# A change to a kernel

A Trainium2 kernel in raw Bass. Each change is traced through the code before it is run; then its result is given, and at the end why.

## The inputs

From the reference program:

~~~python
D_MODEL = 1024
BATCH = 1
SEQ = 512
DEPTH = 1
CONV_CH = D_MODEL
CONV_WIDTH = 31
N_HEADS = 16
HEAD_DIM = 64
ATTN_DIM = N_HEADS * HEAD_DIM
DILATION_GROUPS = ((128, 1), (512, 4), (2048, 16))
ATTN_BLOCK = 128
D_FF = 2816
FFN_CONV_WIDTH = 3
EPS = 1e-6
SPLITS = (2 * CONV_CH, 2 * CONV_CH + ATTN_DIM, 2 * CONV_CH + 2 * ATTN_DIM, 2 * CONV_CH + 3 * ATTN_DIM)
IN_COLS = 2 * CONV_CH + 3 * ATTN_DIM + 2 * D_MODEL
DEPTH_2 = 2
CHUNK = 64
Q_BLOCK = 128
N_MIXERS = 3
HEAD_DIM_2 = D_MODEL // N_HEADS
INNER = N_HEADS * HEAD_DIM_2
IDX_HEADS = 8
IDX_DIM = 64
TOPK_MAX = 256
DIFF_HEADS = N_HEADS // 2
DIFF_DIM = HEAD_DIM_2
ROPE_THETA = 10000.0
LN_EPS = 1e-5
RMS_EPS = 1e-5
ALPHA = (2.0 * DEPTH_2) ** 0.25
BETA = (8.0 * DEPTH_2) ** -0.25
A_IN = 4 * INNER + IDX_HEADS * IDX_DIM + IDX_HEADS + IDX_DIM
B_IN = 4 * INNER
C_IN = 4 * INNER
_drawn_inputs = setup_inputs
def setup_inputs(seed=0):
    out = dict(first_inputs(seed))
    for name, value in second_inputs(seed + 1).items():
        if name != "x":
            out[name + "_2"] = value
    return out
def setup_inputs(seed=0):
    import zlib
    import numpy as np
    out = dict(_drawn_inputs(seed))
    spreads = {}
    factors = {'gate_b': 8.0, 'conv_b': 3.847, 'q_norm_g': 3.914, 'k_norm_g': 3.407, 'ffn_conv_b': 3.867}
    for name, (base, spread) in spreads.items():
        noise = np.random.default_rng([zlib.crc32(name.encode()), seed]).standard_normal(out[name].shape)
        drawn = base * np.exp(spread * noise) if base else spread * noise
        out[name] = __import__('jax').numpy.asarray(drawn.astype(out[name].dtype))
    for name, factor in factors.items():
        out[name] = (out[name] * factor).astype(out[name].dtype)
    return out
~~~

## The kernel

This version passes the check below. Parts that the changes do not touch are left out, as marked.

~~~python
from contextlib import ExitStack
import concourse.bass as bass
import numpy as np
from concourse import mybir
F32 = mybir.dt.float32
F32R = mybir.dt.float32r
ALU = mybir.AluOpType
ACT = mybir.ActivationFunctionType
AX = mybir.AxisListType
P = 128
SEQ = 512
TT = SEQ // P
D = 1024
KT = D // P
HEADS = 16
HD = 64
PAIRS = HEADS // 2
CW = 31
FF = 2816
FT = FF // P
FCW = 3
IH = 8
TOPK = 128
CHUNK = 64
EPS = 1e-6
# ... lines 26 to 28 left out
SLOTS = 4
BIG = 1e30
# ... lines 31 to 46 stand in the diff
    ("up", 2 * FT), ("down", FT), ("idx", 5), ("q2", 8), ("kv2", 16), ("g2", 8), ("out_a", 8),
    ("qk_b", 2), ("v_b", 8), ("stick", 3 * PAIRS - 2), ("out_b", 8),
]
SLAB0, _n = {}, 0
for _name, _count in PHASES:
    SLAB0[_name] = _n
    _n += _count
SLABS = _n
# ... lines 55 to 61 stand in the diff
for _name, _count in TILES:
# ... lines 63 to 68 stand in the diff
for _name, _turned, _after in [("n1", 1, None), ("mix", 0, "gates"), ("n2", 1, "w_out"),
                               ("n3", 1, "up"), ("n4", 1, "g2")]:
# ... lines 71 to 75 left out
A_FILL = [[4, 2, 0, 2]] + 2 * [[2, 2, 0, 2], [2, 2, 0, 2], [1, 1, 0, 2]] + [[1, 1, 0, 2]] + [[2, 2]]
B_FILL = [[3, 1, 0, 2]] + (PAIRS - 2) * [[1, 1, 0, 2]] + [[1, 1, 0, 0]]
# ... lines 78 to 84 left out
A_QUARTERS, A_SLABS = quarters(A_FILL, 0)
B_QUARTERS, B_SLABS = quarters(B_FILL, 0)
# ... lines 87 to 95 left out
OUT_B_BANKS = (0, 1, 2, 3), (4, 5, 6, 7)
# ... lines 97 to 101 left out
CONSTS = dict(ident=P, ones=P, dist=SEQ, nlnw=SEQ, slopes=HEADS, chunk=P, nbig=2 * P,
# ... lines 103 to 111 left out
C_AT, C_W = columns(CONSTS)
S_AT, S_W = columns(SMALL)
def program(nc, x, wstream, consts, small, lnv, out):
    with ExitStack() as ctx:
        def fixed(name, shape, dt=F32):
            return ctx.enter_context(nc.sbuf_tensor(name, shape, dt))
        sems = {}
        def sem(name):
            if name not in sems:
                sems[name] = ctx.enter_context(nc.semaphore(name))
            return sems[name]
        PSUM = ctx.enter_context(nc.psum_tensor("PSUM", [P, 8, SEQ], F32))
        W_HI = fixed("W_HI", [P, SLOTS, SLAB], F32R)
        W_LO = fixed("W_LO", [P, SLOTS, SLAB], F32R)
        X_HI = fixed("X_HI", [P, KT, SEQ], F32R)
        X_LO = fixed("X_LO", [P, KT, SEQ], F32R)
        scope = ExitStack()
        def tmp(name, shape, dt=F32):
            return scope.enter_context(nc.sbuf_tensor(name, shape, dt))
        with nc.sbuf_tensor("O_HI", [P, TT, D], F32R) as O_HI:
            with nc.sbuf_tensor("O_LO", [P, TT, D], F32R) as O_LO:
                pass
        QKV = tmp("QKV", [P, 3, TT, D])
        with nc.sbuf_tensor("HEAD_BIAS", [P, 2, SEQ], F32) as HEAD_BIAS:
# ... lines 136 to 143 left out
        CONV_LO = conv.enter_context(nc.sbuf_tensor("CONV_LO", [P, KT, SEQ], F32R))
        conv.enter_context(nc.sbuf_tensor("pad", [P, KT, CW + 1], F32))
        CONV = conv.enter_context(nc.sbuf_tensor("CONV", [P, KT, SEQ], F32))
        CONV_ROOT = conv.enter_context(nc.sbuf_tensor("CONV_ROOT", [P, 2, SEQ], F32))
# ... lines 148 to 150 left out
        CONV_SQ = CONV_IN[:, :, 0:SEQ]
# ... lines 152 to 155 left out
        QK_HI = attention_buffer("QK_HI", [P, 2, 2, SEQ], F32R)
        QK_LO = attention_buffer("QK_LO", [P, 2, 2, SEQ], F32R)
# ... lines 158 to 166 left out
        GATE_TANH = attention_buffer("GATE_TANH", [P, 1, SEQ])
# ... lines 168 to 171 left out
        INDEX_Q = index_buffer("INDEX_Q", [P, TT, SEQ])
        INDEX_KW = index_buffer("INDEX_KW", [P, TT, IH + HD])
        INDEX_KW_T = index_buffer("INDEX_KW_T", [P, SEQ])
        INDEX_K = index_buffer("INDEX_K", [P, TT, P])
        INDEX_Q_T = index_buffer("INDEX_Q_T", [P, TT, SEQ])
        INDEX_K_T = index_buffer("INDEX_K_T", [P, SEQ])
# ... lines 178 to 184 left out
        def stick_buffer(name, shape, dt=F32):
            return stick.enter_context(nc.sbuf_tensor(name, shape, dt))
# ... lines 187 to 194 left out
        with nc.sbuf_tensor("NORM_GAINS", [P, 2, D], F32) as NORM_GAINS:
# ... lines 196 to 203 left out
        FFN_HI = ffn.enter_context(nc.sbuf_tensor("FFN_HI", [P, FT, SEQ], F32R))
        FFN_LO = ffn.enter_context(nc.sbuf_tensor("FFN_LO", [P, FT, SEQ], F32R))
        ffn.close()
        fixed("AREA", [P, AREA])
        GATE_A = fixed("GATE_A", [P, KT, SEQ])
        GATE_B = fixed("GATE_B", [P, KT, SEQ])
        CONST = fixed("CONST", [P, C_W])
        SMALLS = fixed("SMALLS", [P, S_W])
# ... lines 212 to 218 left out
        RESIDUAL = GATE_B[:, :, :].rearrange("p k s -> p (k s)").rearrange("p (t d) -> p t d", t=TT)
# ... lines 220 to 233 left out
        def pt_block(pt, h, qb):
            return pt[:, h, qb:4 * qb + 1:3, :]
        def pt_count(i, qb, h=1):
            return 6 * i + (1, 2, 3 + h, 5 + h)[qb]
# ... lines 238 to 243 stand in the diff
        tile_free = sem("tile_free")
        def cst(name):
            return CONST[:, C_AT[name]]
        def sml(name):
            return SMALLS[:, S_AT[name]]
        ident = cst("ident")
        st_q, st_k = qscale[:, 0:1], sml("kg")
        def need(eng, name, count):
            if not (isinstance(count, int) and count <= 0):
                eng.wait_ge(sem(name), count + CREDIT)
        def give(eng, *names):
            for name in names:
                eng.sem_inc(sem(name), CREDIT)
        def dup(ap, n):
            return ap.unsqueeze(2).to_broadcast([*ap.shape, n])
        def after(eng, name, count):
            if count > 0:
                eng.wait_ge(sem(name), count)
# ... lines 262 to 266 left out
        def _(sp):
            for t in range(TT):
                sp.dma_start(X_TOKENS[:, t, :], x[t * P:(t + 1) * P, :]).then_inc(x_in[t], 16)
# ... lines 270 to 276 stand in the diff
                    c = slice(n * D // parts, (n + 1) * D // parts)
                    sp.wait_ge(sem("normed"), TT + t + n + 1)
                    sp.dma_start(out[t * P:(t + 1) * P, c], RESIDUAL[:, t, c]).then_inc(sem("stored"), 16)
            sp.wait_ge(sem("stored"), 16 * (TT + 1))
        @block.gpsimd
        def _(pool):
            def remainder(n):
                r = n % SLOTS
                if n in ACT_NEGATED:
                    pool.wait_ge(sem("w_neg_act"), n - ACT_NEGATED.start + 1)
                else:
                    pool.wait_ge(w_hi_in[r], 16 * (n // SLOTS + 1))
                    pool.tensor_scalar(W_LO[:, r, :], W_HI[:, r, :].bitcast(F32), -1.0, 0.0, ALU.mult, ALU.add)\
                        .then_inc(w_neg, 1)
                    pool.wait_ge(w_neg, n + 1 if n < ACT_NEGATED.start else n + 1 - len(ACT_NEGATED))
# ... lines 292 to 301 stand in the diff
        def _(pe):
            def slab_ready(n):
# ... lines 304 to 315 left out
            def turn_scaled(scaled, free):
                for c in range(2):
                    if c:
                        pe.wait_ge(tile_free, free)
                    for t in range(TT):
                        if c == 0:
                            pe.wait_ge(sem("x_scaled"), scaled + t + 1)
                        for k in range(4 * c, 4 * c + 4):
                            mm = pe.transpose(PSUM[:, k, t * P:(t + 1) * P], X_TOKENS[:, t, k * P:(k + 1) * P], ident)
                            if t == TT - 1:
# ... lines 326 to 338 stand in the diff
                            pe.wait_ge(tile_free, t0 - upper if first else t0 + 4 * i + j - 3)
                        for k in range(KT):
                            w = slice(k * P, (k + 1) * P)
                            if first and j == 0:
                                ready(k)
                            mm = mm3(PSUM[:, bank, :], W_HI[:, s, w], W_LO[:, s, w], hi(k), lo(k),
                                     k == 0, k == KT - 1)
                        mm.then_inc(slab_done, 1)
                turn(0, True)
                for i in range(1, PHASE_SLABS[name] // 4):
                    turn(i, False)
            def t_half(bank, s0, kts, hi, lo, free, ready=None, tokens=None, aside=None, slabs=None):
                pe.wait_ge(tile_free, free)
                banks = bank if isinstance(bank, tuple) else range(bank, bank + TT)
                def products(n, t):
                    s = (s0 + n) % SLOTS
                    for kk in range(2):
                        k = 2 * n + kk
                        if ready and t == 0:
                            ready(k)
                        a, w = slice(t * P, (t + 1) * P), slice(kk * SEQ, (kk + 1) * SEQ)
                        lh, ll = (hi[:, t, o_part(k)], lo[:, t, o_part(k)]) if hi is O_HI else (hi[:, k, a], lo[:, k, a])
                        mm = mm3(PSUM[:, banks[t], :], lh, ll, W_HI[:, s, w], W_LO[:, s, w], k == 0, k == kts - 1)
                    return mm
                def slab(n):
                    s = (s0 + n) % SLOTS
                    slab_ready(s0 + n)
                    for kk in range(2):
                        k = 2 * n + kk
                        if ready:
                            ready(k)
                        for t in range(TT):
                            a, w = slice(t * P, (t + 1) * P), slice(kk * SEQ, (kk + 1) * SEQ)
                            lh, ll = (hi[:, t, o_part(k)], lo[:, t, o_part(k)]) if hi is O_HI else (hi[:, k, a], lo[:, k, a])
# ... lines 373 to 380 stand in the diff
                        for n in (kts // 2 - 2, kts // 2 - 1):
                            if t == 0:
                                slab_ready(s0 + n)
                            mm = products(n, t)
                            if t == TT - 1:
                                mm.then_inc(slab_done, 1)
                        if t < TT - 1:
                            mm.then_inc(sem(tokens), 1)
            def t_phase(name, ready=None, kts=KT, hi=X_HI, lo=X_LO, first_bank=0, ahead=0, tokens=None, aside=None):
# ... lines 390 to 401 stand in the diff
                    slab_ready(s0 + n)
                    pe.wait_ge(tile_free, free)
                for k in range(2 * part, 2 * part + 2):
                    w = slice(k * P, (k + 1) * P)
                    mm = mm3(PSUM[:, bank, :], W_HI[:, s, w], W_LO[:, s, w], X_HI[:, k, :], X_LO[:, k, :],
# ... lines 407 to 422 stand in the diff
                    if q == 0:
                        after(pe, f"{a}_qk_lo", 2 * i + 2)
# ... lines 425 to 432 left out
                def turn_p(i, q):
                    after(pe, f"{a}_exp", 8 * i + 2 * q + 2)
                    for h in range(2):
# ... lines 436 to 443 stand in the diff
                            after(pe, f"{a}_pt_lo", pt_count(i, 2, h))
                        at = h * (q + 1) * P if q < 2 else 0
# ... lines 446 to 448 left out
                        if q > 1 or h == 1:
                            mm.then_inc(sem(f"{a}_pturned"), 1)
# ... lines 451 to 457 stand in the diff
                    for q in range(TT):
                        mm = pe.transpose(PSUM[:, out_bank(a, i)[0], q * P:(q + 1) * P], INVERSE[:, o_part(q)], ident)
                    mm.then_inc(sem(f"{a}_iturned"), 1)
                def values(i):
# ... lines 462 to 464 left out
                    for h in range(2):
                        for kb in range(TT):
                            r = slice(4 * kb, 3 * kb + 4)
                            for part in (PT_HI, PT_LO):
                                mm = pe.matmul(PSUM[:, out_bank(a, i)[h], kb * P:], ATT_V[:, kb, h, :],
# ... lines 470 to 480 stand in the diff
                pe.wait_ge(tile_free, t0)
                for i in range(PAIRS):
# ... lines 483 to 507 left out
            def attention_out(last_scores, last_values, fill):
                s0, t0 = SLAB0["attn_out"], TILE0["attn_out"]
                def part(n, ks):
                    s = (s0 + n) % SLOTS
                    for k in ks:
                        w = slice(k * P, (k + 1) * P)
                        pe.wait_ge(sem("a_ol"), k + 1)
                        mm = mm3(PSUM[:, n, :], W_HI[:, s, w], W_LO[:, s, w], O_HI[:, :, o_part(k)], O_LO[:, :, o_part(k)],
                                 k == 0, k == KT - 1)
                    return mm
                fill(PAIRS, 0)
                last_scores()
                fill(PAIRS, 1)
                last_values()
                pe.wait_ge(sem("a_biased"), 8 * PAIRS)
                for n in range(2):
                    slab_ready(s0 + n)
                    part(n, range(KT - 1))
                for n in range(2):
                    part(n, (KT - 1,)).then_inc(slab_done, 1)
                pe.wait_ge(tile_free, t0)
                for n in range(2, KT):
                    slab_ready(s0 + n)
                    part(n, range(KT)).then_inc(slab_done, 1)
            def out_a(last_scores, last_values, fill):
                s0, t0 = SLAB0["out_a"], TILE0["out_a"]
                def ready(k):
                    pe.wait_ge(sem("b_ol"), k + 1)
                pe.wait_ge(sem("b_biased"), 8 * PAIRS)
                pe.wait_ge(sem("b_add"), 2 * PAIRS - 2)
                t_half(0, s0, KT, O_HI, O_LO, TILE0["g2"] + 1, ready, slabs=(0,))
                last_scores()
                t_half(0, s0, KT, O_HI, O_LO, TILE0["g2"] + 1, ready, slabs=(1,))
                last_values()
                t_half(0, s0, KT, O_HI, O_LO, TILE0["g2"] + 1, ready, slabs=(2, 3))
                pe.wait_ge(sem("b_add"), 2 * PAIRS)
                t_half(4, s0 + KT // 2, KT, O_HI, O_LO, t0, tokens="out_a_token")
            def stick_attention():
# ... lines 546 to 611 left out
                s0, t0 = SLAB0["out_b"], TILE0["out_b"]
                def ready(k):
# ... lines 614 to 616 left out
                free = TILE0["stick"]
# ... lines 618 to 623 left out
                pe.wait_ge(sem("c_wt_lo"), 4 * PAIRS)
                t_half(OUT_B_BANKS[1], s0 + KT // 2, KT, O_HI, O_LO, t0, tokens="out_b_token")
# ... lines 626 to 643 stand in the diff
            def turn_residual(ks, bank, ready):
                pe.wait_ge(tile_free, ready)
                for t in range(TT):
                    for k in ks:
# ... lines 648 to 658 stand in the diff
                w = slice(k * n, (k + 1) * n)
# ... lines 660 to 691 stand in the diff
                s = (SLAB0["qk_b"] + j) % SLOTS
                slab_ready(SLAB0["qk_b"] + j)
# ... lines 694 to 706 left out
        def _(act):
            def copy_x(name, scale):
                act.wait_ge(slab_done, X_FREE[name])
                for k in range(KT):
                    act.wait_ge(sem("x_turned"), X_TURNS[name] + k + 1)
                    act.activation(X_HI[:, k, :], PSUM[:, k, :], ACT.Copy,
                                   scale=scale[:, k:k + 1] if scale is not None else 1.0).then_inc(sem("x_hi"), 1)
# ... lines 714 to 723 left out
            def copy_tokens(name, j0, halves, first_bank=0):
                s0 = SLAB0[name]
                for n in halves:
                    i, c = n // 2, n % 2
                    act.wait_ge(slab_done, s0 + 4 * n + 4)
                    for t in range(TT):
                        dst = QKV[:, bass.ds(i + j0, 1), t, c * SEQ:(c + 1) * SEQ]
                        bank = (first_bank + 4 * c) % 8 + t
                        act.activation(dst, PSUM[:, bank:bank + 1, :], ACT.Copy).then_inc(tile_free, 1)
            def load_exp_table():
                act.activation(warm[:, :], zero[:, :], ACT.Exp).then_inc(sem("warmed"), 1)
            def attention(a, sq, sk, name, table, begun=None):
                s0 = SLAB0[name]
# ... lines 737 to 743 stand in the diff
                    act.activation(V_HI, QKV[:, 2, :, o_part(i)].rearrange("p t (h d) -> p t h d", d=HD), ACT.Copy)\
                        .then_inc(sem(f"{a}_v_hi"), 1)
# ... lines 746 to 756 left out
                def pt_hi(i, q, h=None):
# ... lines 758 to 760 left out
                    if h is None:
                        dst, src = pt_block(PT_HI, slice(0, 2), q), \
                            PSUM[:, TURN_BANK[q], 0:2 * n].rearrange("p (h b c) -> p h b c", h=2, c=P)
                    else:
                        dst, src = pt_block(PT_HI, h, q), PSUM[:, TURN_BANK[h], 0:n].rearrange("p (b c) -> p b c", c=P)
# ... lines 766 to 772 left out
                def inverse_t(i):
                    after(act, "a_iturned", i + 1)
                    after(act, "a_o", i)
                    act.activation(INVERSE[:, :], PSUM[:, out_bank("a", i)[0], :], ACT.Copy).then_inc(sem("a_it"), 1)
                def out_hi(i):
                    after(act, f"{a}_o", i + 1)
                    act.activation(O_HI[:, :, o_part(i)], QKV[:, 1, :, o_part(i)], ACT.Copy).then_inc(sem(f"{a}_oh"), 1)
                def gate(n):
                    act.wait_ge(slab_done, s0 + n + 1)
# ... lines 782 to 796 stand in the diff
                qk_hi(0, 0)
                qk_hi(0, 1)
# ... lines 799 to 872 left out
            def conv_square(k):
                act.wait_ge(sem("conv_step"), 2 * CW * (k // 2 + 1))
                act.activation(CONV_SQ[:, k, :], CONV[:, k, :], ACT.Square).then_inc(sem("conv_sq"), 1)
            for n in range(5):
                s0, j, c = SLAB0["qkv"] + 4 * n, n // 2, n % 2
                for k in range(3):
# ... lines 879 to 885 stand in the diff
                    conv_square(k)
            def conv_silu():
                act.wait_ge(sem("conv_mean"), 1)
                act.activation(CONV_ROOT[:, 0, :], CONV_ROOT[:, 0, :], ACT.Sqrt).then_inc(sem("conv_root"), 1)
# ... lines 890 to 893 left out
                for k in range(KT):
                    act.wait_ge(sem("conv_silu"), k + 1)
                    act.activation(CONV_HI[:, k, :], CONV[:, k, :], ACT.Copy).then_inc(sem("conv_hi"), 1)
# ... lines 897 to 915 stand in the diff
            for k in range(KT):
                act.wait_ge(sem("mixed"), k + 1)
                act.activation(X_HI[:, k, :], GATE_A[:, k, :], ACT.Copy, scale=0.5).then_inc(sem("x_hi"), 1)
            load_root_table()
            root_mean_squares(RESIDUAL, X_TOKENS, 1, lambda t: (tile_free, TILE0["w_out"] + TT + t + 1))
# ... lines 921 to 923 left out
            for i in range(0, FT // 2):
                for m in range(2):
                    for v in range(2):
                        act.wait_ge(slab_done, s0 + 4 * i + 2 * m + v + 1)
                        need(act, "u_lo", 2 * i + m - 1)
                        act.activation(FFN_CONV[:, 2 * m + v, :], PSUM[:, 2 * m + v, :], ACT.Identity,
                                       scale=SMALLS[:, bass.ds(i * 12 + (S_AT["fw"].start + (2 * m + v) * 3 + 2), 1)],
# ... lines 931 to 940 left out
            for k in range(KT):
                act.wait_ge(sem("x_turned"), X_TURNS["n3"] + k + 1)
                act.activation(X_HI[:, k, :], PSUM[:, (k + 4) % KT, :], ACT.Copy).then_inc(sem("x_hi"), 1)
            s0 = SLAB0["idx"]
            act.wait_ge(slab_done, s0 + 4)
            for t in range(TT):
                act.activation(INDEX_Q[:, t, :], PSUM[:, 4 + t, :], ACT.Copy).then_inc(tile_free, 1)
            act.wait_ge(slab_done, s0 + 5)
            act.activation(INDEX_KW_T[0:IH + HD, :], PSUM[0:IH + HD, 0, :], ACT.Copy).then_inc(tile_free, 1)
# ... lines 950 to 960 stand in the diff
                need(act, "i_scores", u + 1)
# ... lines 962 to 967 stand in the diff
            attention("b", -(HD ** -0.5), 1.0, "g2", B_QUARTERS, lambda: copy_tokens("kv2", 1, (3,)))
            layer_root(1)
            act.wait_ge(slab_done, X_FREE["n4"])
# ... lines 971 to 1048 left out
        def _(dve):
# ... lines 1050 to 1071 left out
            def add_residual(name, c, t, first_bank=0):
                token_done(name, c, t)
                r = RESIDUAL[:, t, c * SEQ:(c + 1) * SEQ]
                bank = (first_bank + 4 * c) % 8 + t
                dve.tensor_tensor(r, PSUM[:, bank, :], r, ALU.add).then_inc(tile_free, 1)
            def attention(a, sq, sk, bias, name, table):
                t0 = TILE0[name]
                def head_bias(i):
                    after(dve, "a_biased", 8 * i)
                    for h in range(2):
                        dve.scalar_tensor_tensor(HEAD_BIAS[:, h, :], cst("dist"), cst("slopes")[:, 2 * i + h:2 * i + h + 1],
# ... lines 1083 to 1089 stand in the diff
                    after(dve, f"{a}_v_hi", i + 1)
                    dve.tensor_tensor(V_LO, QKV[:, 2, :, o_part(i)].rearrange("p t (h d) -> p t h d", d=HD),
# ... lines 1092 to 1106 left out
                def pt_lo(i, q, h=None):
# ... lines 1108 to 1110 left out
                    if h is None:
                        src = PSUM[:, TURN_BANK[q], 0:2 * n].rearrange("p (h b c) -> p h b c", h=2, c=P)
                    else:
                        src = PSUM[:, TURN_BANK[h], 0:n].rearrange("p (b c) -> p b c", c=P)
                    dve.tensor_tensor(pt_block(PT_LO, both, q), src, pt_block(PT_HI, both, q).bitcast(F32),
                                      ALU.subtract).then_inc(sem(f"{a}_pt_lo"), 1)
                def gate(n):
                    if a == "a":
# ... lines 1119 to 1121 left out
                        dve.wait_ge(tile_free, t0 + n + 1)
                        g = GATE_A[:, tile, :]
# ... lines 1124 to 1130 stand in the diff
                        dve.sem_inc(tile_free, 1)
                def gates(i, q):
# ... lines 1133 to 1213 left out
                step = sem("rope_step")
# ... lines 1215 to 1284 left out
            def head_squares(j, tiles=range(TT)):
                dve.wait_ge(tile_free, TILE0["qkv"] + 8 * j + 8)
                for t in tiles:
# ... lines 1288 to 1292 left out
                    dve.wait_ge(sem("q_sq"), n + 1)
                    dve.tensor_reduce(head_ms[:, n, :], QK_SQ[:, n % 2, :].rearrange("p (h e) -> p h e", e=HD),
# ... lines 1295 to 1301 stand in the diff
            dve.wait_ge(sem("conv_inv"), 1)
            for k in range(KT):
                dve.tensor_tensor(CONV[:, k, :], CONV[:, k, :], CONV_ROOT[:, 1, :], ALU.mult).then_inc(sem("conv_scaled"), 1)
# ... lines 1305 to 1320 left out
                    dve.tensor_tensor(v, v, dup(head_ms[:, j * TT + t, :], HD), ALU.mult).then_inc(sem("q_normal"), 1)
            dve.wait_ge(sem("q_normal"), 8)
# ... lines 1323 to 1328 left out
            for k in range(KT):
                g = GATE_A[:, k, :]
                dve.wait_ge(slab_done, s0 + k + 1)
# ... lines 1332 to 1334 left out
                dve.tensor_tensor(g, g, GATE_B[:, k, :], ALU.add).then_inc(sem("mixed"), 1)
                dve.wait_ge(sem("mixed"), k + 1)
                dve.sem_inc(tile_free, 1)
# ... lines 1338 to 1347 stand in the diff
            rms_scale(RESIDUAL, X_TOKENS, 1, TT - 1)
            lo_x("n2", sml("g2"))
# ... lines 1350 to 1373 left out
                                      ALU.subtract).then_inc(sem("u_lo"), 1)
# ... lines 1375 to 1383 left out
            dve.wait_ge(tile_free, TILE0["idx"] + 4)
            for t in range(TT):
                rope(INDEX_Q[:, t, :], IH, trig("cos", t), trig("sin", t), t).then_inc(sem("rope_step"), 1)
            dve.wait_ge(tile_free, TILE0["idx"] + 6)
            for t in range(TT):
                rope(INDEX_KW[:, t, IH:], 1, trig("cos", t), trig("sin", t), TT + t).then_inc(sem("rope_step"), 1)
            dve.wait_ge(sem("rope_step"), 4 * TT)
            dve.sem_inc(sem("i_roped"), TT)
            dve.wait_ge(sem("rope_step"), 8 * TT)
# ... lines 1393 to 1395 left out
            dve.sem_inc(sem("i_roped"), 1)
# ... lines 1397 to 1426 left out
            dve.wait_ge(tile_free, TILE0["kv2"] + 8)
# ... lines 1428 to 1430 left out
                        .then_inc(sem("rope_step"), 1)
            dve.wait_ge(sem("rope_step"), 4 * 16)
# ... lines 1433 to 1570 left out
    w_in, wa, wb, up = i["w_in"][0], i["w_in_a_2"][0], i["w_in_b_2"][0], i["w_up"][0]
# ... lines 1572 to 1575 left out
    qkv, gates = t_slabs(w_in[:, 2 * D:5 * D]), (f(w_in[:, 5 * D:6 * D]), f(w_in[:, 6 * D:7 * D]))
# ... lines 1577 to 1613 left out
    return dict(x=np.ascontiguousarray(i["x"][0]), wstream=np.ascontiguousarray(weight_stream(i)),
                consts=np.ascontiguousarray(constants()), small=np.ascontiguousarray(small_inputs(i)),
                lnv=np.ascontiguousarray(np.stack([i["ln_g_2"], i["ln_b_2"]])))
~~~

## The check

Each version is built for the chip and then run in the instruction-level simulator with its race detector on. The run must end, and the outputs must be finite and agree with the reference within bounds. A version can fail by a data race, a semaphore race, a deadlock, NaN or inf, wrong values, a read of memory that it has not written, or a refusal by the build. The simulator fills memory that was never written with NaN and refuses most reads of bytes that still belong to an earlier tile.

## Change 1, to the kernel above

~~~diff
--- before.py
+++ after.py
@@ -31,16 +31,16 @@
 MARK = -3e38
 CREDIT = 8
 SCORE_BANK, OUT_BANK, TURN_BANK, SLAB_BANK, QK_BANK = (0, 1), (2, 3), (4, 5), 6, 7
-FIRST_QK_BANK = dict(a=(QK_BANK, TURN_BANK[1]), b=SCORE_BANK)
-FIRST_SLAB_BANK = dict(a=SLAB_BANK, b=OUT_BANK[1])
+FIRST_QK_BANK, FIRST_SLAB_BANK = SCORE_BANK, OUT_BANK[1]
 LAST_OUT_BANK = dict(a=OUT_BANK, b=(SLAB_BANK, QK_BANK))
 def out_bank(a, i):
     return OUT_BANK if i < PAIRS - 1 else LAST_OUT_BANK[a]
-def qk_bank(a, i, j):
-    return QK_BANK if i else FIRST_QK_BANK[a][j]
-def slab_bank(a, n):
-    return SLAB_BANK if n else FIRST_SLAB_BANK[a]
+def qk_bank(i, j):
+    return QK_BANK if i else FIRST_QK_BANK[j]
+def slab_bank(n):
+    return SLAB_BANK if n else FIRST_SLAB_BANK
 CONV_STEPS = KT * CW
+INDEX_TURNS = ((TT, 0), (0, 1), (1, 2), (2, 3), (3, 0))
 AREA = 29984
 PHASES = [
     ("glu", 2 * KT), ("qkv", 20), ("early", 4), ("v_tail", 4), ("conv_out", 8), ("gates", 12), ("attn_out", 8), ("w_out", 8),
@@ -55,7 +55,7 @@
 SLAB_END = {name: SLAB0[name] + count for name, count in PHASES}
 TILES = [
     ("glu", 16), ("qkv", 20), ("early", 4), ("v_tail", 4), ("conv_out", 8), ("gates", 12), ("attn_out", 8), ("w_out", 8),
-    ("up", 2 * FT), ("down", 8), ("idx", 6), ("q2", 8), ("x_idx", 5), ("kv2", 16), ("g2", 8), ("out_a", 8),
+    ("up", 2 * FT), ("down", 8), ("idx", 6), ("x_idx", 5), ("q2", 8), ("kv2", 16), ("g2", 8), ("out_a", 8),
     ("qk_b", 2), ("v_b", 8), ("stick", 3 * PAIRS - 2), ("out_b", 8),
 ]
 TILE0, _n = {}, 8
@@ -63,6 +63,7 @@
     TILE0[_name] = _n
     _n += _count
 PHASE_SLABS = dict(PHASES)
+EARLY_REMAINDER = [SLAB_END[name] - 1 for name in ("w_out", "down", "out_a")]
 ACT_NEGATED = range(SLOTS, SLAB_END["early"])
 X0, X_TURNS, X_FREE = {}, {}, {}
 _hi = _turn = 0
@@ -238,6 +239,7 @@
         def o_part(k):
             return slice(k * P, (k + 1) * P)
         const_in, x_in = sem("const_in"), [sem(f"x_in{t}") for t in range(TT)]
+        res_in = [[sem(f"res_in{c}{t}") for t in range(TT)] for c in range(2)]
         w_hi_in = [sem(f"w_hi_in{r}") for r in range(SLOTS)]
         w_lo_in = [sem(f"w_lo_in{r}") for r in range(SLOTS)]
         w_neg, slab_done = sem("w_neg"), sem("slab_done")
@@ -270,7 +272,12 @@
             sp.dma_start(CONST[:, :], consts).then_inc(const_in, 16)
             sp.dma_start(SMALLS[:, :], small).then_inc(const_in, 16)
             sp.wait_ge(tile_free, TILE0["attn_out"] + 8)
-            sp.dma_start(RESIDUAL, x.rearrange("(t p) d -> p t d", p=P)).then_inc(sem("res_in"), 16)
+            for c in range(2):
+                for t in range(TT):
+                    if c or t:
+                        sp.wait_ge(slab_done, SLAB0["w_out"] + (4 + t // 2 if c else t))
+                    cols = slice(c * SEQ, (c + 1) * SEQ)
+                    sp.dma_start(RESIDUAL[:, t, cols], x[t * P:(t + 1) * P, cols]).then_inc(res_in[c][t], 16)
             for t in range(TT):
                 parts = 2 if t == TT - 1 else 1
                 for n in range(parts):
@@ -292,10 +299,12 @@
                 pool.dma_start(W_LO[:, r, :], wstream[n], accum_op=ALU.add).then_inc(w_lo_in[r], 16)
             pool.memset(zero[:, :], 0.0).then_inc(sem("filled"), 1)
             for n in range(SLABS):
+                if n - 1 in EARLY_REMAINDER:
+                    remainder(n - 1)
                 if n >= SLOTS:
                     pool.wait_ge(slab_done, n - SLOTS + 1)
                 pool.dma_start(W_HI[:, n % SLOTS, :], wstream[n]).then_inc(w_hi_in[n % SLOTS], 16)
-                if n:
+                if n and n - 1 not in EARLY_REMAINDER:
                     remainder(n - 1)
             remainder(SLABS - 1)
         @block.tensor
@@ -326,13 +335,13 @@
                                 mm.then_inc(sem("x_turned"), 1)
             def x_ready(name, least=0):
                 return lambda k: pe.wait_ge(sem("x_lo"), X0[name] + max(k, least) + 1)
-            def f_phase(name, ready, hi=lambda k: X_HI[:, k, :], lo=lambda k: X_LO[:, k, :], upper=0, wide=False):
+            def f_phase(name, ready, hi=lambda k: X_HI[:, k, :], lo=lambda k: X_LO[:, k, :], upper=0, wide=False, first_bank=0):
                 s0, t0 = SLAB0[name], TILE0[name]
                 def turn(i, first):
                     for j in range(4):
                         s = (s0 + 4 * i + j) % SLOTS
                         slab_ready(s0 + 4 * i + j)
-                        bank = j + 4 * (i % 2) * wide
+                        bank = first_bank + j + 4 * (i % 2) * wide
                         if wide:
                             pe.wait_ge(tile_free, t0 + max(0, 4 * i + j - 7))
                         else:
@@ -373,8 +382,8 @@
                             mm = mm3(PSUM[:, banks[t], :], lh, ll, W_HI[:, s, w], W_LO[:, s, w], k == 0, k == kts - 1)
                     mm.then_inc(slab_done, 1)
                 for n in slabs or range(kts // 2 - (2 if tokens else 0)):
-                    if aside and n == aside[0]:
-                        aside[1]()
+                    if aside and n in aside:
+                        aside[n]()
                     slab(n)
                 if tokens:
                     for t in range(TT):
@@ -390,12 +399,11 @@
                 s0, t0, n = SLAB0[name], TILE0[name], kts // 2
                 t_half(first_bank, s0, kts, hi, lo, t0 - ahead, ready)
                 t_half(4 - first_bank, s0 + n, kts, hi, lo, t0, tokens=tokens, aside=aside)
-            def t_loop(name, turns):
+            def t_loop(name, turns, first_bank=0):
                 s0, t0 = SLAB0[name], TILE0[name]
-                pe.wait_ge(tile_free, t0)
                 for i in range(0, turns):
                     for c in range(2):
-                        t_half(4 * c, s0 + 8 * i + 4 * c, KT, X_HI, X_LO, t0 + 8 * i + 4 * c - 4)
+                        t_half((first_bank + 4 * c) % 8, s0 + 8 * i + 4 * c, KT, X_HI, X_LO, t0 + 8 * i + 4 * c - 4)
             def slab_quarter(n, part, s0, bank, free):
                 s = (s0 + n) % SLOTS
                 if part == 0:
@@ -407,16 +415,15 @@
                              k == 0, k == KT - 1)
                 if part == 3:
                     mm.then_inc(slab_done, 1)
-            def softmax_attention(a, name, table):
+            def softmax_attention(a, name, table, ahead, qk_ready):
                 s0, t0 = SLAB0[name], TILE0[name]
                 def fill(i, q, some=slice(None)):
                     for n, part in table[i, q][some]:
-                        free = t0 + n if n > 1 else t0 + n * (a == "a") if n else t0 - (8 if a == "a" else 4)
-                        slab_quarter(n, part, s0, slab_bank(a, n), free)
+                        slab_quarter(n, part, s0, slab_bank(n), t0 + n if n > 1 else t0 if n else t0 - ahead)
                 def turn_qk(i, j):
                     after(pe, f"{a}_qk_lo", 2 * i + j if i else 0)
                     for t in range(TT):
-                        mm = pe.transpose(PSUM[:, qk_bank(a, i, j), t * P:(t + 1) * P], QKV[:, j, t, o_part(i)], ident)
+                        mm = pe.transpose(PSUM[:, qk_bank(i, j), t * P:(t + 1) * P], QKV[:, j, t, o_part(i)], ident)
                     mm.then_inc(sem(f"{a}_turned"), 1)
                 def scores(i, q):
                     par, n, c = i % 2, (q + 1) * P, slice(q * P, (q + 1) * P)
@@ -436,8 +443,6 @@
                         bank = TURN_BANK[q if q < 2 else h]
                         if q == 0 or q == 1 and h == 0:
                             after(pe, f"{a}_pt_lo", pt_count(i - 1, 3, q))
-                            if i == 0:
-                                after(pe, f"{a}_qk_lo", 2)
                         elif q == 2:
                             after(pe, f"{a}_pt_lo", pt_count(i, h))
                         elif q == 3:
@@ -451,7 +456,7 @@
                 def turn_inverse(i):
                     after(pe, f"{a}_spread", i + 1)
                     after(pe, f"{a}_add", 2 * i)
-                    if i == 0 and a == "b":
+                    if i == 0:
                         pe.wait_ge(tile_free, t0 + 1)
                     if i == PAIRS - 1 and a == "b":
                         pe.wait_ge(tile_free, t0 + PHASE_SLABS[name])
@@ -470,11 +475,8 @@
                                                part[:, h, r, :].rearrange("p b q -> p (b q)"),
                                                start=kb == 0 and part is PT_HI, stop=kb == TT - 1 and part is PT_LO)
                     mm.then_inc(sem(f"{a}_pv"), 1)
-                if a == "a":
-                    pe.wait_ge(sem("q_normal"), 8)
-                else:
-                    pe.wait_ge(tile_free, t0 - 4)
-                    pe.wait_ge(sem("rope_step"), 4 * 16)
+                pe.wait_ge(tile_free, t0 - ahead)
+                pe.wait_ge(*qk_ready)
                 turn_qk(0, 0)
                 turn_qk(0, 1)
                 fill(0, 0, slice(2))
@@ -626,18 +628,18 @@
             pe.wait_ge(const_in, 32)
             transpose_x("n1", X_SCALED, lambda t: (sem("x_scaled"), t + 1))
             f_phase("glu", x_ready("n1"))
-            t_loop("qkv", 2)
-            t_half(0, SLAB0["qkv"] + 16, KT, X_HI, X_LO, TILE0["qkv"] + 12)
+            t_loop("qkv", 2, first_bank=4)
+            t_half(4, SLAB0["qkv"] + 16, KT, X_HI, X_LO, TILE0["qkv"] + 12)
             for n in range(A_EARLY):
                 for part in range(4):
-                    slab_quarter(n, part, SLAB0["early"], 4 + n, TILE0["early"] - 4)
+                    slab_quarter(n, part, SLAB0["early"], n, TILE0["early"] - 4)
             pe.wait_ge(tile_free, TILE0["early"])
             pe.wait_ge(sem("conv_sum"), KT - 1)
-            pe.matmul(PSUM[:, 0, :], cst("ones"), CONV_SQ[:, 0, :], start=True, stop=True).then_inc(sem("conv_ms"), 1)
-            t_half(4, SLAB0["v_tail"], KT, X_HI, X_LO, TILE0["v_tail"])
+            pe.matmul(PSUM[:, 4, :], cst("ones"), CONV_SQ[:, 0, :], start=True, stop=True).then_inc(sem("conv_ms"), 1)
+            t_half(0, SLAB0["v_tail"], KT, X_HI, X_LO, TILE0["v_tail"])
             f_phase("conv_out", lambda k: pe.wait_ge(sem("conv_lo"), k + 1), lambda k: CONV_HI[:, k, :],
-                    lambda k: CONV_LO[:, k, :], upper=4)
-            attention_out(*softmax_attention("a", "gates", A_QUARTERS))
+                    lambda k: CONV_LO[:, k, :], upper=4, first_bank=4)
+            attention_out(*softmax_attention("a", "gates", A_QUARTERS, 8, (sem("q_normal"), 8)))
             t_phase("w_out", x_ready("mix"), ahead=4, tokens="w_out_token")
             turn_scaled(TT, TILE0["up"])
             f_phase("up", x_ready("n2"))
@@ -648,11 +650,11 @@
                         mm = pe.transpose(PSUM[:, bank + k - ks[0], t * P:(t + 1) * P], RESIDUAL[:, t, k * P:(k + 1) * P], ident)
                         if t == TT - 1:
                             mm.then_inc(sem("x_turned"), 1)
-            t_phase("down", lambda k: pe.wait_ge(sem("u_lo"), k + 1 + CREDIT), FT, FFN_HI, FFN_LO, first_bank=4,
-                    tokens="down_token", aside=(4, lambda: turn_residual(range(0, 4), 4, TILE0["down"] + 4)))
+            t_phase("down", lambda k: pe.wait_ge(sem("u_lo"), k + 1 + CREDIT), FT, FFN_HI, FFN_LO, first_bank=4, ahead=4,
+                    tokens="down_token", aside={4: lambda: turn_residual(range(0, 4), 4, TILE0["down"] + 4)})
             s0, t0 = SLAB0["idx"], TILE0["idx"]
             t_half(4, s0, KT, X_HI, X_LO, t0 - 4, x_ready("n3", 3),
-                   aside=(1, lambda: turn_residual(range(4, 8), 0, TILE0["down"] + 8)))
+                   aside={1: lambda: turn_residual(range(4, 8), 0, TILE0["down"] + 8)})
             s, n = (s0 + 4) % SLOTS, IH + HD
             slab_ready(s0 + 4)
             for k in range(KT):
@@ -660,32 +662,41 @@
                 mm = mm3(PSUM[0:n, 0, :], W_HI[:, s, w], W_LO[:, s, w], X_HI[:, k, :], X_LO[:, k, :],
                          k == 0, k == KT - 1)
             mm.then_inc(slab_done, 1)
-            s0, t0, i0 = SLAB0["q2"], TILE0["q2"], TILE0["idx"]
-            t_half(4, s0, KT, X_HI, X_LO, i0 + 4)
-            pe.wait_ge(tile_free, i0 + 5)
-            for t in range(TT):
-                mm = pe.transpose(PSUM[:, 1, t * n:(t + 1) * n], INDEX_KW_T[0:n, t * P:(t + 1) * P],
-                                  CONST[0:n, C_AT["ident"].start:C_AT["ident"].start + n])
-            mm.then_inc(sem("i_kw"), 1)
-            t_half(0, s0 + 4, KT, X_HI, X_LO, t0)
-            pe.wait_ge(tile_free, TILE0["x_idx"])
-            pe.wait_ge(sem("i_roped"), TT + 1)
-            for k in range(TT + 1):
+            s0, t0, i0, turned0 = SLAB0["q2"], TILE0["q2"], TILE0["idx"], TILE0["x_idx"]
+            def turn_weights():
+                pe.wait_ge(tile_free, i0 + 5)
                 for t in range(TT):
-                    src = INDEX_Q[:, t, k * P:(k + 1) * P] if k < TT else INDEX_K[:, t, :]
-                    mm = pe.transpose(PSUM[:, k, t * P:(t + 1) * P], src, ident)
-                mm.then_inc(sem("i_turned"), 1)
-            give(pe, "i_scores")
-            pe.wait_ge(tile_free, TILE0["x_idx"] + 5)
-            for u in range(3 * IH):
-                qb, h = u // IH + 1, u % IH
-                r = slice(h % 2 * HD, h % 2 * HD + HD)
-                need(pe, "i_relu", u - 3)
-                pe.matmul(PSUM[:, u % 4, 0:(qb + 1) * P], INDEX_Q_T[r, h // 2, qb * P:(qb + 1) * P],
-                          INDEX_K_T[r, 0:(qb + 1) * P], start=True, stop=True).then_inc(sem("i_scores"), 1)
+                    mm = pe.transpose(PSUM[:, 1, t * n:(t + 1) * n], INDEX_KW_T[0:n, t * P:(t + 1) * P],
+                                      CONST[0:n, C_AT["ident"].start:C_AT["ident"].start + n])
+                mm.then_inc(sem("i_kw"), 1)
+            def turn_index(some):
+                pe.wait_ge(sem("i_roped"), TT + 1)
+                for k, bank in some:
+                    pe.wait_ge(tile_free, turned0 + (k == TT - 1))
+                    for t in range(TT):
+                        src = INDEX_Q[:, t, k * P:(k + 1) * P] if k < TT else INDEX_K[:, t, :]
+                        mm = pe.transpose(PSUM[:, bank, t * P:(t + 1) * P], src, ident)
+                    mm.then_inc(sem("i_turned"), 1)
+            def index_scores(step):
+                if step == 0:
+                    give(pe, "i_scores")
+                    pe.wait_ge(tile_free, turned0 + 5)
+                for u in range(4 * step, 4 * step + 4):
+                    qb, h = u // IH + 1, u % IH
+                    r = slice(h % 2 * HD, h % 2 * HD + HD)
+                    need(pe, "i_relu", u - 3)
+                    pe.matmul(PSUM[:, u % 4, 0:(qb + 1) * P], INDEX_Q_T[r, h // 2, qb * P:(qb + 1) * P],
+                              INDEX_K_T[r, 0:(qb + 1) * P], start=True, stop=True).then_inc(sem("i_scores"), 1)
+            def scores_beside(k):
+                if 0 < k < 3 * IH // 4:
+                    index_scores(k)
+            t_half(4, s0, KT, X_HI, X_LO, i0 + 4,
+                   aside={1: turn_weights, 2: lambda: turn_index(INDEX_TURNS[:4]), 3: lambda: turn_index(INDEX_TURNS[4:])})
+            index_scores(0)
+            t_half(4, s0 + 4, KT, X_HI, X_LO, t0 + 4, scores_beside)
             need(pe, "i_relu", 3 * IH)
             t_loop("kv2", 2)
-            out_a(*softmax_attention("b", "g2", B_QUARTERS))
+            out_a(*softmax_attention("b", "g2", B_QUARTERS, 4, (sem("rope_step"), 4 * 16)))
             turn_scaled(2 * TT, TILE0["qk_b"])
             ready = x_ready("n4", 1)
             for j in range(2):
@@ -737,7 +748,7 @@
                 def qk_hi(i, j):
                     after(act, f"{a}_turned", 2 * i + j + 1)
                     after(act, f"{a}_scores", 4 * i - 4)
-                    act.activation(QK_HI[:, i % 2, j, :], PSUM[:, qk_bank(a, i, j), :], ACT.Copy, scale=(sq, sk)[j])\
+                    act.activation(QK_HI[:, i % 2, j, :], PSUM[:, qk_bank(i, j), :], ACT.Copy, scale=(sq, sk)[j])\
                         .then_inc(sem(f"{a}_qk_hi"), 1)
                 def v_hi(i):
                     after(act, f"{a}_pv", i)
@@ -782,15 +793,15 @@
                     if a == "a":
                         half, tile = A_GATES[n]
                         if half:
-                            act.activation(GATE_B[:, tile, :], PSUM[:, SLAB_BANK, :], ACT.Tanh, scale=0.5,
+                            act.activation(GATE_B[:, tile, :], PSUM[:, slab_bank(n), :], ACT.Tanh, scale=0.5,
                                            bias=half_gate_b[:, KT + tile:KT + tile + 1]).then_inc(tile_free, 1)
                         else:
                             after(act, "a_gated", tile)
-                            act.activation(GATE_TANH[:, 0, :], PSUM[:, SLAB_BANK, :], ACT.Tanh, scale=0.5,
+                            act.activation(GATE_TANH[:, 0, :], PSUM[:, slab_bank(n), :], ACT.Tanh, scale=0.5,
                                            bias=half_gate_b[:, tile:tile + 1]).then_inc(tile_free, 1)
                     else:
                         after(act, "b_gated", n)
-                        act.activation(GATE_TANH[:, 0, :], PSUM[:, slab_bank(a, n), :], ACT.Tanh, scale=0.5).then_inc(sem("b_gate"), 1)
+                        act.activation(GATE_TANH[:, 0, :], PSUM[:, slab_bank(n), :], ACT.Tanh, scale=0.5).then_inc(sem("b_gate"), 1)
                 def gates(i, q):
                     for n in slabs_done(table, i, q):
                         gate(n)
@@ -879,7 +890,7 @@
                     negate(s0 + SLOTS + k)
                 act.wait_ge(slab_done, s0 + 4)
                 for t in range(TT):
-                    act.activation(QKV[:, j, t, c * SEQ:(c + 1) * SEQ], PSUM[:, 4 * c + t, :], ACT.Copy)\
+                    act.activation(QKV[:, j, t, c * SEQ:(c + 1) * SEQ], PSUM[:, 4 - 4 * c + t, :], ACT.Copy)\
                         .then_inc(tile_free, 1)
                 negate(s0 + SLOTS + 3)
                 for k in ((0, 1), (2, 3), (), (4, 5), (6, 7))[n]:
@@ -897,19 +908,19 @@
             act.wait_ge(sem("half_bias"), 1)
             for n in range(A_EARLY):
                 act.wait_ge(slab_done, SLAB0["early"] + n + 1)
-                act.activation(GATE_B[:, n, :], PSUM[:, 4 + n, :], ACT.Tanh, scale=0.5,
+                act.activation(GATE_B[:, n, :], PSUM[:, n, :], ACT.Tanh, scale=0.5,
                                bias=half_gate_b[:, KT + n:KT + n + 1]).then_inc(tile_free, 1)
             conv_silu()
             act.wait_ge(slab_done, SLAB0["v_tail"] + 4)
             for t in range(TT):
-                act.activation(QKV[:, 2, t, SEQ:], PSUM[:, 4 + t, :], ACT.Copy).then_inc(tile_free, 1)
+                act.activation(QKV[:, 2, t, SEQ:], PSUM[:, t, :], ACT.Copy).then_inc(tile_free, 1)
             act.wait_ge(sem("q_ms"), 1)
             act.activation(head_ms[:, :, :], head_ms[:, :, :], ACT.Sqrt).then_inc(sem("q_root"), 1)
             load_exp_table()
             for i in range(0, 2):
                 for j in range(4):
                     act.wait_ge(slab_done, SLAB0["conv_out"] + 4 * i + j + 1)
-                    act.activation(GATE_A[:, bass.ds(4 * i + j, 1), :], PSUM[:, j:j + 1, :], ACT.Copy)\
+                    act.activation(GATE_A[:, bass.ds(4 * i + j, 1), :], PSUM[:, 4 + j:5 + j, :], ACT.Copy)\
                         .then_inc(tile_free, 1)
             attention("a", st_q, st_k, "gates", A_QUARTERS)
             act.wait_ge(slab_done, X_FREE["mix"])
@@ -950,11 +961,15 @@
             act.wait_ge(sem("i_kw"), 1)
             act.activation(INDEX_KW[:, :, :], PSUM[:, 1, 0:TT * (IH + HD)].rearrange("p (t n) -> p t n", t=TT),
                            ACT.Copy).then_inc(tile_free, 1)
-            copy_tokens("q2", 0, range(2), first_bank=4)
-            for k in range(TT + 1):
-                act.wait_ge(sem("i_turned"), k + 1)
+            for n, (k, bank) in enumerate(INDEX_TURNS):
+                act.wait_ge(sem("i_turned"), n + 1)
                 dst = INDEX_Q_T[:, k, :] if k < TT else INDEX_K_T[:, :]
-                act.activation(dst, PSUM[:, k, :], ACT.Copy).then_inc(tile_free, 1)
+                act.activation(dst, PSUM[:, bank, :], ACT.Copy).then_inc(tile_free, 1)
+            def second_queries(c):
+                act.wait_ge(slab_done, SLAB0["q2"] + 4 * c + 4)
+                for t in range(TT):
+                    act.activation(QKV[:, 0, t, c * SEQ:(c + 1) * SEQ], PSUM[:, 4 + t, :], ACT.Copy).then_inc(tile_free, 1)
+            second_queries(0)
             give(act, "i_relu")
             for u in range(3 * IH):
                 n = (u // IH + 2) * P
@@ -962,6 +977,7 @@
                 need(act, "i_acc", u - 3)
                 act.activation(INDEX_RELU[:, u % 4, 0:n], PSUM[:, u % 4, 0:n], ACT.Relu, scale=HD ** -0.5)\
                     .then_inc(sem("i_relu"), 1)
+            second_queries(1)
             load_exp_table()
             copy_tokens("kv2", 1, range(3))
             act.wait_ge(sem("i_acc"), CREDIT + 3 * IH)
@@ -1083,7 +1099,7 @@
                                                  cst("nlnw"), ALU.mult, ALU.add).then_inc(sem("a_hb"), 1)
                 def qk_lo(i, j):
                     after(dve, f"{a}_qk_hi", 2 * i + j + 1)
-                    dve.scalar_tensor_tensor(QK_LO[:, i % 2, j, :], PSUM[:, qk_bank(a, i, j), :], (sq, sk)[j],
+                    dve.scalar_tensor_tensor(QK_LO[:, i % 2, j, :], PSUM[:, qk_bank(i, j), :], (sq, sk)[j],
                                              QK_HI[:, i % 2, j, :].bitcast(F32),
                                              ALU.mult, ALU.subtract).then_inc(sem(f"{a}_qk_lo"), 1)
                 def v_lo(i):
@@ -1124,7 +1140,7 @@
                         dve.scalar_tensor_tensor(g, GATE_TANH[:, 0, :], 1.0, g, ALU.add, ALU.mult).then_inc(sem("a_gated"), 1)
                     else:
                         after(dve, "b_gate", n + 1)
-                        dve.scalar_tensor_tensor(GATE_A[:, n, :], GATE_TANH[:, 0, :], 1.0, PSUM[:, slab_bank(a, n), :],
+                        dve.scalar_tensor_tensor(GATE_A[:, n, :], GATE_TANH[:, 0, :], 1.0, PSUM[:, slab_bank(n), :],
                                                  ALU.add, ALU.mult)\
                             .then_inc(sem("b_gated"), 1)
                         after(dve, "b_gated", n + 1)
@@ -1295,7 +1311,7 @@
                                       AX.X, ALU.add).then_inc(sem("q_ss"), 1)
             head_squares(0, [0, 1])
             dve.wait_ge(sem("conv_ms"), 1)
-            dve.tensor_scalar(CONV_ROOT[:, 0, :], PSUM[:, 0, :], 1.0 / D, EPS, ALU.mult, ALU.add)\
+            dve.tensor_scalar(CONV_ROOT[:, 0, :], PSUM[:, 4, :], 1.0 / D, EPS, ALU.mult, ALU.add)\
                 .then_inc(sem("conv_mean"), 1)
             dve.wait_ge(sem("conv_root"), 1)
             dve.reciprocal(CONV_ROOT[:, 1, :], CONV_ROOT[:, 0, :]).then_inc(sem("conv_inv"), 1)
@@ -1338,10 +1354,11 @@
                 if k:
                     mix_lo(k - 1)
             mix_lo(KT - 1)
-            dve.wait_ge(sem("res_in"), 16)
             for t in range(TT):
+                dve.wait_ge(res_in[0][t], 16)
                 add_residual("w_out", 0, t)
             for t in range(TT):
+                dve.wait_ge(res_in[1][t], 16)
                 add_residual("w_out", 1, t)
                 if t:
                     rms_scale(RESIDUAL, X_TOKENS, 1, t - 1)
~~~

### Trace

1. Inventory, in diff order.
   - Constants: first qk banks become (0,1) and first slab bank 3 for both attentions; INDEX_TURNS is added; TILES puts `x_idx` before `q2`; EARLY_REMAINDER is added.
   - SP: `res_in` becomes eight semaphores with eight DMAs into RESIDUAL.
   - Pool: three remainders move ahead of the next W_HI load.
   - PE helpers: `f_phase` first_bank, `aside` dictionary, `t_loop` loses its `tile_free` wait, `slab_quarter` waits change, `turn_p` loses a `qk_lo` wait, `turn_inverse` waits for both attentions.
   - PE body: qkv, early, conv_ms, v_tail and conv_out swap bank halves; down gets ahead=4; q2, index turns and index scores are interleaved.
   - ACT and DVE: matching banks, `second_queries`, `res_in` waits.

2. Does qkv overwrite live banks now that `pe.wait_ge(tile_free, t0)` is gone? Glu uses banks 0 to 3, and its own start needed `tile_free` 8. With Q = TILE0["qkv"] = 24, trip i=0 c=0 writes banks 4..7 after Q-4; glu never touches them, and x_ready("n1") covered the n1 transposes. c=1 writes 0..3 after Q, all glu tiles freed. i=1 c=0 writes 4..7 after Q+4, c=1 writes 0..3 after Q+8. The extra half writes 4..7 after Q+12, when tiles 8..11 are out. ACT reads `4 - 4 * c + t`: n=0 bank 4, n=1 bank 0, n=4 bank 4. These agree.

3. Early writes banks 0..3 after TILE0["early"]-4 = Q+16, which frees tiles 12..15 of banks 0..3. conv_ms writes bank 4 after Q+20, the last qkv half. V_tail writes 0..3 after all four early frees; ACT reads bank n, then t. Conv_out writes 4+j: is DVE's conv_ms read of bank 4 ordered? Its first product waits `conv_lo` 1, and that comes after `conv_mean`, the instruction that reads bank 4. Second turn waits t0+4+j-3, which frees tile j. ACT reads `4 + j:5 + j`. Closed.

4. Attention "a" start, with t0 = TILE0["gates"]. `pe.wait_ge(tile_free, t0 - ahead)` is t0-8, so v_tail's banks 0..3 are free, then `q_normal` 8. Transposes go to 0 and 1; `qk_hi` and `qk_lo` read `qk_bank(i, j)`. Scores(0,0) overwrite 0 and 1 after `a_qk_lo` 2. Slab 0 goes to bank 3 after t0-8. Slab 1 goes to bank 6 after t0, when eight conv_out copies are out; slab 2 after t0+2. Both ACT gate branches read `slab_bank(n)`. A's DVE gate multiplies SBUF values only.

5. Does dropping `after(pe, f"{a}_qk_lo", 2)` in `turn_p` expose bank 5? No first transpose lands there now. Banks 4 and 5 held conv_out tiles, and `turn_p` waits `a_exp`, produced by ACT after its in-order conv_out copies; the Trainium skill's PSUM page calls ScalarE's queue strict FIFO. Bank 3 is used by values(0) after turn_inverse(0), whose `tile_free` t0+1 means gate 0 was read. Slab 0 ends within fill(0,0) (four quarters), so gate 0 does not wait on a later PE step. No cycle.

6. Pool. At n = SLAB_END["w_out"], `remainder(n - 1)` writes W_LO slot (n-1)%4. Loading W_HI[n-1] had already waited `slab_done` n-4, so slab n-5 is finished. The later call is skipped by `n - 1 not in EARLY_REMAINDER`, so each remainder runs once and the `w_neg` order is unchanged.

7. SP. The first residual piece waits TILE0["attn_out"]+8, after GATE_B's last mixing read. The last waits `slab_done` w_out+5, that is slab index 4. PE reaches it with `tile_free` TILE0["w_out"] only, not with any residual add. DVE waits `res_in[c][t]` before the add of exactly that [t, c] piece. No cycle and no unwritten read.

8. Down. First half writes 4..7 after t0-4; up uses 0..3 only, and bank 4..7 reads for n2 ended before x_ready("n2") let up proceed. Its inputs wait `u_lo` per k. The second half writes 0..3 at t0. `aside` key 4 lies in range(9), so turn_residual still runs at its old place; key 1 lies in range(4) for idx.

9. Index turns, i0 = TILE0["idx"], turned0 = i0+6. Q2's first half takes 4..7 after i0+4. Aside 1 writes bank 1 after i0+5. Its closure variable n is still 72, since `t_half` has its own n. Aside 2 waits `i_roped` 5 (DVE depends only on idx frees), then turned0, and writes banks 0,1,2,3 for k=4,0,1,2; bank 1's INDEX_KW read is the sixth idx free. Aside 3 sends k=3 to bank 0 after turned0+1, which is ACT's copy of (4,0). ACT walks INDEX_TURNS in the same order, so the fifth copy gives turned0+5. No DVE increment is printed between these.

10. Index scores. index_scores(0) waits turned0+5, then writes u=0..3 to banks 0..3. ACT next runs second_queries(0), needing q2+4 slabs, already issued, giving turned0+9 = TILE0["q2"]+4. The second q2 half waits exactly that for 4..7. scores_beside runs for k=1..5: u=4..7, middle 12..15, last 20..23, 24 in all. u=4 needs relu 1, freeing bank 0; u=23 needs relu 20, freeing bank 3. ACT's relu needs `i_acc` u-3 from DVE. The DVE accumulation lines are left out; the printed DVE wait on TILE0["kv2"]+8 stands after them. No cycle is visible.

11. Kv2 without the old wait: c=0 writes 0..3 after TILE0["kv2"]-4 and `need(pe, "i_relu", 3 * IH)`, so all relu reads ended. c=1 writes 4..7 after TILE0["kv2"], meaning second_queries(1) is complete. The new TILES order (x_idx 5, then q2 8) matches ACT's increment order. Attention "b" gets ahead 4 and `rope_step` 64, the same values as before.

12. Weighing: no fault found. The riskiest new access is kv2's write of banks 0..3 while second queries still drain; `need(pe, "i_relu", 3 * IH)` closes it. Next is values(0) in bank 3, closed by `pe.wait_ge(tile_free, t0 + 1)`. What remains is risk in the left-out DVE index lines. The forecast is a pass.

Verdict before the run: it passes the check (chance of passing: 83 in 100).

### Result

The version passed the check.

## Why change 1 passed

A near version failed with a data race:

~~~text
PsumBankConflict: PSUM bank conflict (core 0): Activation READ(PSUM) and the earlier PE WRITE(PSUM) both use PSUM bank 6, partitions 0-31, and nothing orders them: the earlier instruction is PE instruction #1338 and engine Activation is only synchronized with PE instructions through #1319.
Prior Instruction I-2856 :  PE Matmult out=[dt.float32@PSUM_set+3072:[[4096, 128], [1, 512]]] in=[dt.float32r@X_HI_set+1024:[[4096, 128], [1, 512]], dt.float32r@W_LO_set+1280:[[4096, 128], [1, 128]]] start_tensor_calc=False stop_tensor_calc=False tile_size=(128, 128) tile_position=(0, 0) 
[cut]
~~~

From that version to this one:

~~~diff
--- before.py
+++ after.py
@@ -794,9 +794,9 @@
                         half, tile = A_GATES[n]
                         if half:
-                            act.activation(GATE_B[:, tile, :], PSUM[:, SLAB_BANK, :], ACT.Tanh, scale=0.5,
+                            act.activation(GATE_B[:, tile, :], PSUM[:, slab_bank(n), :], ACT.Tanh, scale=0.5,
                                            bias=half_gate_b[:, KT + tile:KT + tile + 1]).then_inc(tile_free, 1)
                         else:
                             after(act, "a_gated", tile)
-                            act.activation(GATE_TANH[:, 0, :], PSUM[:, SLAB_BANK, :], ACT.Tanh, scale=0.5,
+                            act.activation(GATE_TANH[:, 0, :], PSUM[:, slab_bank(n), :], ACT.Tanh, scale=0.5,
                                            bias=half_gate_b[:, tile:tile + 1]).then_inc(tile_free, 1)
                     else:
~~~

The easiest place to break was the first gate slab of attention "a". The change moves slab 0 from bank 6 to bank 3: `FIRST_SLAB_BANK` is `OUT_BANK[1]`, and the PE's `fill` writes `slab_bank(n)`. Both ACT branches now read `PSUM[:, slab_bank(n), :]`, so gate 0 reads the bank its product filled. `act.wait_ge(slab_done, s0 + n + 1)` orders it after slab 0, and `pe.wait_ge(tile_free, t0 + 1)` in `turn_inverse` keeps bank 3 until the read is over.

The near version kept `SLAB_BANK` in those two branches. Gate 0 then read bank 6, which slab 1 may fill as soon as `tile_free` reaches `t0`, without waiting for gate 0. The message fits: PSUM offset 3072 is 6 * 512, the write is a weight product from X_HI at 1024, that is k = 2, and ACT is synchronized only through PE #1319 while the write is #1338. Slab 1 and gate 0 are the likely pair. Before the change, slab 0 of "a" also used bank 6 and slab 1 waited `t0 + 1`, so the constant was right.

The deciding rule comes from the message and the Trainium skill's PSUM page: two engines on one bank and quadrant must be ordered. The page adds that a collision raises an error and spoils reads; this pair on a chip is not run.

The trace in hindsight. The forecast was right. Step 4 decided it: it put slab 0 in bank 3, slab 1 in bank 6 after `t0`, and noted that both ACT gate branches read `slab_bank(n)`. Step 5 closed the reuse of bank 3. Step 12 ranked other accesses as riskiest.

Steps 3, 5, 9 and 10 leaned partly on left-out lines: the `conv_lo` producer, `quarters`, the rope waits and the index accumulation. The pass settles those doubts for the simulator only.

To carry over. When a change moves one slab of a phase to another PSUM bank, check that every reader on every engine, in each branch, takes the bank from the same function as the writer. The old bank's next writer may no longer wait for that reader, and then a reader left on the old bank is a race.
